# A change to a kernel

A Trainium2 kernel in raw Bass. Each change is traced through the code before it is run; then its result is given, and at the end why.

## The inputs

From the reference program:

~~~python
D_MODEL = 1024
BATCH = 1
SEQ = 256
DEPTH = 2
HEAD_DIM = 64
N_HEADS_A = 4
N_HEADS_B = 4
N_HEADS_C = 4
N_HEADS_D = 4
N_KV_D = 2
DIFF_DIM = HEAD_DIM // 2
IDX_HEADS = 8
IDX_DIM = 64
TOPK_MAX = 256
WINDOW = 128
BLOCK = 128
D_FF = 4 * D_MODEL
D_PLE = 256
ROPE_THETA = 10000.0
EPS = 1e-6
NEG_INF = -1e30
MIX_WIDTH = (N_HEADS_A + N_HEADS_B + N_HEADS_C + N_HEADS_D) * HEAD_DIM
SPLIT_WIDTHS = (
    N_HEADS_A * HEAD_DIM, N_HEADS_A * HEAD_DIM, N_HEADS_A * HEAD_DIM,
    IDX_HEADS * IDX_DIM, IDX_DIM, IDX_HEADS,
    N_HEADS_B * HEAD_DIM, N_HEADS_B * HEAD_DIM, N_HEADS_B * HEAD_DIM,
    N_HEADS_B,
    N_HEADS_C * HEAD_DIM, N_HEADS_C * HEAD_DIM, N_HEADS_C * HEAD_DIM,
    N_HEADS_D * HEAD_DIM, N_KV_D * HEAD_DIM, N_KV_D * HEAD_DIM,
)
D_IN = sum(SPLIT_WIDTHS)
D_MIX = D_MODEL
A_DIM = D_MIX // 4
A_GROUPS = 4
A_CHUNK = 128
B_HEAD_DIM = 128
B_DIM = D_MIX // 2
B_HEADS = B_DIM // B_HEAD_DIM
B_CONV = 4
B_CHUNK = 64
C_HEAD_DIM = 64
C_QBLOCK = 128
def setup_inputs(seed=0):
    out = dict(first_inputs(seed))
    for name, value in second_inputs(seed + 1).items():
        if name != "x":
            out[name + "_2"] = value
    return out
def setup_inputs(seed=0):
    import zlib
    import numpy as np
    out = dict(_drawn_inputs(seed))
    spreads = {}
    factors = {'lambda_q2': 3.304,
     'a_ln_g_2': 25.028,
     'a_ln_b_2': 28.665,
     'a_bs_2': 7.547,
     'b_norm_g_2': 14.982}
    for name, (base, spread) in spreads.items():
        noise = np.random.default_rng([zlib.crc32(name.encode()), seed]).standard_normal(out[name].shape)
        drawn = base * np.exp(spread * noise) if base else spread * noise
        out[name] = __import__('jax').numpy.asarray(drawn.astype(out[name].dtype))
    for name, factor in factors.items():
        out[name] = (out[name] * factor).astype(out[name].dtype)
    return out
~~~

## The kernel

This version passes the check below. Parts that the changes do not touch are left out, as marked.

~~~python
import math
from contextlib import ExitStack
import numpy as np
import concourse.bass as bass
from concourse import mybir
F32 = mybir.dt.float32
F32R = mybir.dt.float32r
I32 = mybir.dt.int32
U32 = mybir.dt.uint32
ALU = mybir.AluOpType
ACT = mybir.ActivationFunctionType
AX_X = mybir.AxisListType.X
P = 128
D = 1024
S = 256
NTB = S // P
# ... lines 17 to 42 left out
R = 5
H = 4
LEAD = 4
SLOT = 2048
HALF = FF2 // 2
JT = HALF // P
UNITS_E = 6 * KT
assert JT * D == KT * HALF and 16 * HALF == (R + H) * SLOT + 2 * KT * S
# ... lines 51 to 54 left out
def consts():
    i = np.arange(P)
    s_, t_ = i[:, None], i[None, :]
    cols, at = [], {}
    def put(name, a):
        a = np.asarray(a, np.float32).reshape(P, -1)
        at[name] = (sum(c.shape[1] for c in cols), a.shape[1])
        cols.append(a)
    half = HD // 2
# ... lines 64 to 71 left out
    put("nm", np.concatenate([np.zeros((P, P)), causal], 1))
    slide = np.where(i[None, :] > i[:, None], 0.0, BIG)
    put("nm_slide", np.concatenate([slide, causal], 1))
    for tb in range(NTB):
# ... lines 76 to 101 left out
    return np.ascontiguousarray(np.concatenate(cols, 1)), at
class Signal:
    def __init__(self, sem):
        self.sem, self.made, self.seen = sem, 0, {}
# ... lines 106 to 108 left out
def build(nc, at, n_const, const_d, w, out_d):
# ... lines 110 to 112 left out
    def sig(name):
        return Signal(ctx.enter_context(nc.semaphore(name)))
# ... lines 115 to 124 left out
    ring = sb("ring", [P, R, SLOT])
    ring_lo = parts_at("ring_lo", ring_base, 0, [P, R, SLOT])
    ring_hi = sb("ring_hi", [P, H, SLOT], F32R)
# ... lines 128 to 131 left out
    X = sb("X", [P, NTB, D])
# ... lines 133 to 141 left out
    C = sb("C", [P, n_const])
# ... lines 143 to 153 left out
    def c(name):
        o, n = at[name]
        return C[:, o:o + n]
# ... lines 157 to 224 left out
    GAIN8, GAIN_T = ar(o - 4608, P)[0:KT, :], ar(o - 4096, KT)
# ... lines 226 to 308 left out
    x_loaded = [sig("x_loaded0"), sig("x_loaded1")]
    c_loaded = [sig("first_tables_loaded"), sig("tables_loaded")]
    pos_loaded = sig("positions_loaded")
    rows_loaded = sig("rows_loaded")
    gain_loaded, gain_turned = sig("gain_rows_loaded"), sig("gain_column_made")
    x_scaled = [sig("tokens_times_gain0"), sig("tokens_times_gain1")]
    loaded = sig("params_loaded")
    vec_loaded = [sig("vec_loaded0"), sig("vec_loaded1")]
    misc_loaded = sig("misc_loaded")
# ... lines 318 to 323 stand in the diff
    x_full = [sig("x_full0"), sig("x_full1")]
    x_hi = [sig("x_high0"), sig("x_high1")]
    x_taken = [sig("x_taken0"), sig("x_taken1")]
    g_dve, g_act = sig("g_taken_dve"), sig("g_taken_act")
    t_full = [sig("t_full0"), sig("t_full1")]
    t_taken = [sig("t_taken0"), sig("t_taken1")]
    s_ssq, s_rstd, xn_ready = sig("ssq_ready"), sig("rstd_ready"), sig("xn_ready")
    s_ms = sig("ms_ready")
    beta_taken = sig("beta_rows_taken")
# ... lines 333 to 380 left out
    def uses_pieces(W, pieces):
        uses, c0 = [[], []], 0
        for n0, n1 in pieces:
            v = W[:, n0:n1].rearrange("(j k p) n -> j p k n", j=2, p=P)
            for j in range(2):
                uses[j].append((v[j], c0, n1 - n0))
# ... lines 387 to 393 left out
        n = v.shape[1]
        return [[(v[:, k:k + per], None, per)] for k in range(0, n, per)]
    def uses_pair(Wg, Wu, ch):
        g = Wg[:, ch * CH2:(ch + 1) * CH2].rearrange("(j k p) n -> j p k n", j=2, p=P)
        u = Wu[:, ch * CH2:(ch + 1) * CH2].rearrange("(j k p) n -> j p k n", j=2, p=P)
        return [[(g[j], 0, CH2), (u[j], CH2, CH2)] for j in range(2)]
    IN_CHUNKS = [[(A_IQ, A_IK)], [(A_IK, A_IK + 512)], [(A_Q, A_V)], [(A_IK + 512, A_IK + 1024)], [(A_IK + 1024, A_IK + 1536)],
                 [(A_IK + 1536, A_IK + 2048)], [(A_V, A_IQ), (A_IK + 2048, D_IN)]]
    assert sorted(x for ch in IN_CHUNKS for x in ch) == [(0, 512), (512, 768), (768, 1280), (1280, 1792), (1792, 2304), (2304, 2816), (2816, 3328), (3328, D_IN)]
# ... lines 403 to 408 stand in the diff
    for l in range(DEPTH):
        for pieces in IN_CHUNKS:
            TILES += uses_pieces(w["w_in"][l], pieces)
        rows = uses_rows(w["w_out"][l])
        TILES += rows[2:] + rows[:2]
        for n0 in range(0, D_FF, 512):
            TILES += uses_cols(w["w_mlp_up"][l], n0, n0 + 512)
        TILES += uses_rows(w["w_mlp_down"][l])
        TILES += uses_rows(w["w_ple_proj"][l]) + uses_rows(w["w_ple_gate"][l])
# ... lines 418 to 435 left out
    def _(sp):
        def small_parameters():
            def load(dst, src):
                sp.dma_start(dst, src, allow_slow_non_contiguous=True).then_inc(loaded.sem, 16)
            for q, name in enumerate(("lambda_q1", "lambda_k1", "lambda_q2", "lambda_k2")):
# ... lines 441 to 444 left out
            load(p_alog, w["b_a_log_2"].rearrange("l h -> (l h)").partition_broadcast(P))
            load(p_dt, w["b_dt_bias_2"].rearrange("l h -> (l h)").partition_broadcast(P))
            load(p_bn, w["b_norm_g_2"].partition_broadcast(P))
        def later_parameters():
            def load(dst, src):
                sp.dma_start(dst, src, allow_slow_non_contiguous=True).then_inc(loaded.sem, 16)
            load(ALN[:, 0], w["a_ln_g_2"].partition_broadcast(P))
            load(ALN[:, 1], w["a_ln_b_2"].partition_broadcast(P))
            load(RW[:, :, :], w["moe_router_2"][0].rearrange("(k p) e -> p k e", p=P))
# ... lines 454 to 464 stand in the diff
                small_parameters()
            if n == R + 2:
                later_parameters()
            if n == R + 4:
                sp.dma_start(C[:, c1:], const_d[:, c1:]).then_inc(c_loaded[1].sem, 16)
            if n >= R:
                sp.wait_ge(w_used.sem, n - R + 1)
# ... lines 472 to 478 stand in the diff
        def expert(i, e):
            ds = bass.ds(e, 1)
            for j in range(UNITS_E):
                u, c0 = j % KT, HALF * (j // (2 * KT) % 2)
                sp.wait_ge(w_used.sem, i * UNITS_E + (U0 + j - KT + 1))
                if j < 4 * KT:
                    src = (wu if j // KT % 2 else wg)[ds, u * P:(u + 1) * P, c0:c0 + HALF].rearrange("e p n -> p (e n)")
                else:
                    h0 = HALF * (j // KT - 4)
                    src = wd[ds, h0:h0 + HALF, :].rearrange("e (p k) n -> p (e k n)", p=P)[:, u * HALF:(u + 1) * HALF]
                sp.dma_start(e_raw[:, u, :], src).then_inc(e_slot[u].sem, 16)
        sp.wait_ge(w_used.sem, U0)
        with sp.Fori(0, NE) as i:
            expert(i, i)
        sp.wait_ge(m_flag.sem, 1)
        over = sp.value_load(FLAG[0:1, 0:1], min_val=0, max_val=1)
        with sp.If(over > 0):
            with sp.Fori(NE, 2 * NE) as i:
                expert(i, i - NE)
        for q, (tb, cs) in enumerate([(0, slice(0, D)), (1, slice(0, D // 2)), (1, slice(D // 2, D))]):
            sp.wait_ge(f_out.sem, q + 1)
            sp.dma_start(out_d[0, tb * P:(tb + 1) * P, cs], XN[:, tb, cs]).then_inc(out_done.sem, 16)
        sp.wait_ge(out_done.sem, 16 * 3)
# ... lines 502 to 550 left out
    def _(pe):
        n_t, n_x, n_p = [0, 0], [0, 0], [0, 0]
# ... lines 553 to 555 left out
        def weights():
# ... lines 557 to 559 left out
            return n % H, n % R
        def weights_high():
            n = n_use["pe"]
            n_use["pe"] += 1
            pe.wait_ge(w_hi.sem, n + 1)
            return n % H, n % R, n
        def weights_low(slots):
            pe.wait_ge(w_lo.sem, slots[2] + 1)
        def product_high(out, ah, al, bh, bl, start, stop, **kw):
# ... lines 569 to 587 left out
        def chunk_made(banks, by, times=1):
            for e in by:
                made[e] += times
# ... lines 591 to 595 left out
        def transposes(i, pairs, parts=False, act_takes=False, other=False):
# ... lines 597 to 601 left out
            n = n_x if parts else n_p if act_takes else n_t
            n[i] += 1
            t_free[i] = (x_taken[i] if parts else p_taken if act_takes else t_taken[i], n[i])
            last.then_inc((x_full[i] if parts else p_full if act_takes else t_full[i]).sem, 1)
# ... lines 606 to 608 left out
        def token_transposes(src, tb, ready):
            for i in range(2):
                ready(tb)
                transposes(i, [(T[i][:, k * P:(k + 1) * P], src[:, tb, (4 * i + k) * P:(4 * i + k + 1) * P]) for k in range(4)], parts=True)
        def cols_tile(slots, j, tb, width, bank, groups=range(4), product=product, dst=G):
            bh, bl = slot_cols_of(ring_hi, slots[0], width), slot_cols_of(ring_lo, slots[1], width)
# ... lines 615 to 618 left out
            return last
        def rows_tile(slots, m, ah, al, k0, n, tb, out, groups=range(4), product=product):
            bh, bl = slot_rows_of(ring_hi, slots[0], m), slot_rows_of(ring_lo, slots[1], m)
            toks = slice(tb * P, (tb + 1) * P)
            for q in groups:
                k, h = q // 2, q % 2
                cs = slice(h * 512, (h + 1) * 512)
                last = product(out[:, h, :], ah[:, k0 + k, toks], al[:, k0 + k, toks], bh[:, k, cs], bl[:, k, cs],
                               k0 + k == 0, k0 + k == n - 1)
# ... lines 628 to 634 stand in the diff
                    bank_free_t(0)
# ... lines 636 to 643 stand in the diff
            high(0)
# ... lines 645 to 654 stand in the diff
            part(slots[0], 0, 1, range(4), product_of_high_tokens)
            for j in range(ahead, 3):
                last = low(j)
            if slots_per_half == 2:
                last = low(3)
            if slots_per_half == 2:
                last.then_inc(g_half.sem, 1)
            for j in range(LEAD):
                if j == 0:
                    bank_free_t(0)
                if j == slots_per_half:
                    bank_free_t(1)
                banks_free(banks_of(j, 1))
                if j == 2 and slots_per_half == 1:
                    low(3)
                if j == LEAD - 1 and tail:
                    part(slots[j], j, 1, range(1), product)
                    tail()
                    last = part(slots[j], j, 1, range(1, 4), product)
# ... lines 674 to 682 stand in the diff
            banks_free(banks)
            for j in range(2):
                slots = weights()
                for tb in range(NTB):
                    last = cols_tile(slots, j, tb, width, banks[tb], dst=dst)
                last.then_inc(w_used.sem, 1)
            chunk_made(banks, by)
        def tokens_made(by):
            for tb in range(NTB):
                chunk_made([2 * tb, 2 * tb + 1], by)
        def product_rows(ah, al, n_tiles, by, behind, tail, rows_made=None, sums_of=g_of, second_free=None):
            banks_free(range(4))
            for t in range(n_tiles - LEAD):
# ... lines 696 to 707 left out
            for tb in range(NTB):
                for j in range(LEAD):
                    k0 = 2 * (n_tiles - LEAD + j)
                    if tb == 0:
                        if rows_made:
                            rows_made(n_tiles - LEAD + j)
                        slots.append(weights())
                    elif j == LEAD - 1:
                        rows_tile(slots[j], 2, ah, al, k0, 2 * n_tiles, tb, sums_of(tb), range(1))
                        tail()
                    last = rows_tile(slots[j], 2, ah, al, k0, 2 * n_tiles, tb, sums_of(tb), range(1 if tb and j == LEAD - 1 else 0, 4))
                    if tb:
                        last.then_inc(w_used.sem, 1)
                    elif j == LEAD - 1:
                        last.then_inc(g_half.sem, 1)
            tokens_made(by)
        def last_product(src, ready, by, tail):
            def part(slots, j, tb, groups, product):
                return rows_tile(slots, 2, xTh, xTl, 2 * j, KT, tb, g_of(tb), groups, product)
# ... lines 727 to 729 left out
            for j in range(LEAD):
                if j == 2:
                    bank_free_t(1)
                slots.append(weights_high())
                part(slots[j], j, 0, range(4), product_high)
                if j == 2:
                    weights_low(slots[0])
                    part(slots[0], 0, 0, range(4), product_low)
                    token_transposes(src, 1, ready)
            for j in range(1, LEAD):
                weights_low(slots[j])
                last = part(slots[j], j, 0, range(4), product_low)
# ... lines 742 to 745 left out
            for h in range(2):
                for j in range(LEAD):
                    if h and j == 1:
                        tail()
                    last = part(slots[j], j, 1, (h, h + 2), product)
# ... lines 751 to 754 left out
            tokens_made(by)
        def product_tokens(src, ready, by, tail, after_first=None):
            lead(src, ready, lambda slots, j, tb, groups, product: rows_tile(slots, 2, xTh, xTl, 2 * j, KT, tb, g_of(tb), groups, product),
                 lambda j, tb: [2 * tb, 2 * tb + 1], 2, tail, after_first)
            tokens_made(by)
# ... lines 760 to 762 left out
        pe.wait_ge(c_loaded[0].sem, 16)
        for l in range(DEPTH):
            def xn_block(tb):
                pe.wait_ge(xn_ready.sem, xn_ready.next("pe"))
            def x_block(tb):
                pe.wait_ge(d2pe.sem, d2pe.next("pe"))
            def x_raw(tb):
                pe.wait_ge(x_loaded[tb].sem, 16)
            if l == 0:
                pe.wait_ge(gain_loaded.sem, 16)
                pe.transpose(G[:, 1, 0:KT], GAIN8, ident[0:KT, 0:KT]).then_inc(gain_turned.sem, 1)
# ... lines 774 to 780 stand in the diff
            def head_source(q, tb):
                col = QK_COLS[q]
                if isinstance(col, tuple):
                    return IKD[:, {A_IK: 0, D_K: 1, D_K + 64: 2}[col[1]], tb, :]
                return PROJ[:, tb, col:col + P]
            def head_transposes(i, first, n):
                transposes(i, [(T[i][:, k * S + tb * P:k * S + tb * P + P], head_source(first + k, tb)) for k in range(n) for tb in range(NTB)],
                           act_takes=i == 0)
            def rotated_transposes(first, tb, s, bank=None):
# ... lines 790 to 834 left out
            widths = [sum(n1 - n0 for n0, n1 in pieces) for pieces in IN_CHUNKS[5:]]
            def last_columns(j, tb):
                bank = Sp[:, j // 2, :] if tb else G[:, 2 - 2 * (j // 2), :]
                width = widths[j // 2]
                bh, bl = slot_cols_of(ring_hi, last_cols[j][0], width), slot_cols_of(ring_lo, last_cols[j][1], width)
# ... lines 840 to 847 left out
            for j in range(LEAD):
                last_cols.append(weights())
# ... lines 850 to 855 left out
            def masks(u):
# ... lines 857 to 866 left out
                masked.append(u)
            def logits(u):
# ... lines 869 to 876 left out
                if kind == "b":
                    for n, m in enumerate(ORDER):
# ... lines 879 to 882 left out
                for n, m in enumerate(ORDER):
# ... lines 884 to 909 left out
            def output_transposes(tb, half):
# ... lines 911 to 919 left out
                if other:
                    half_taken.append(t_free[0])
# ... lines 922 to 924 left out
            def out_rows(j, tb, groups=range(4)):
                if len(out_slots) == j:
                    out_slots.append(weights())
                bh, bl = slot_rows_of(ring_hi, out_slots[j][0], 2), slot_rows_of(ring_lo, out_slots[j][1], 2)
# ... lines 929 to 996 left out
            token_transposes(XN, 0, xn_block)
# ... lines 998 to 1007 left out
            def hidden_columns(ch, j):
                slots = weights()
                bh, bl = slot_cols_of(ring_hi, slots[0], 512), slot_cols_of(ring_lo, slots[1], 512)
# ... lines 1011 to 1028 left out
            first_cols(XN, xn_block, [512, 512], ("act",), ahead=2)
# ... lines 1030 to 1044 left out
            product_rows(hTh, hTl, 16, ("dve",), (own_embedding,), lambda: token_transposes(X, 0, x_block), hidden_made)
# ... lines 1046 to 1051 left out
            product_tokens(X, x_block, ("act",), lambda: token_transposes(XN, 0, xn_block) if l + 1 < DEPTH else token_transposes(X, 0, x_block), embed_second)
# ... lines 1053 to 1078 left out
        for l in range(DEPTH):
# ... lines 1080 to 1087 left out
            first_cols(X, x_block, [IN2_CHUNKS[i][1] - IN2_CHUNKS[i][0] for i in SEQ2[:2]], ("act",), 1, ("dve", "act"))
            ones = c("upper1")[:, P:2 * P]
            for q, i in enumerate(SEQ2):
                n0, n1 = IN2_CHUNKS[i]
                b = 2 * (q % 2)
                if 1 <= i <= 3:
                    banks_free([b, b + 1])
                    out = G[:, b:b + 2, :].rearrange("p b (m s) -> p (b m) s", m=2)
                    for j in range(2):
                        sh, sl = weights()
                        wh, wl = slot_cols_of(ring_hi, sh, 512), slot_cols_of(ring_lo, sl, 512)
# ... lines 1099 to 1198 left out
            for i in range(8):
                for half, rows in enumerate(HALVES):
# ... lines 1201 to 1254 left out
            token_transposes(XN, 0, xn_block)
# ... lines 1256 to 1259 left out
            if l == 0:
                product_tokens(XN, xn_block, ("dve",), lambda: token_transposes(X, 0, x_block))
            else:
                last_product(XN, xn_block, ("dve",), lambda: token_transposes(X, 0, x_block))
            if l == 0:
# ... lines 1265 to 1269 left out
                def turned_columns(ch, j):
                    slots = weights()
                    bh, bl = slot_cols_of(ring_hi, slots[0], 512), slot_cols_of(ring_lo, slots[1], 512)
# ... lines 1273 to 1290 left out
                first_cols(X, x_block, [512, 512], ())
# ... lines 1292 to 1302 left out
                product_rows(hT2h, hT2l, FT2 // 2, ("dve",), (), lambda: token_transposes(X, 0, x_block), turned_made,
                             lambda tb: G[:, 2:4, :] if tb else Sp, lambda: pe.wait_ge(f_added.sem, 2 * (NCH2 - 2)))
        def route(tb, ks, low):
            toks = slice(tb * P, (tb + 1) * P)
            for k in ks:
                if low:
# ... lines 1309 to 1327 left out
        token_transposes(X, 1, x_half)
        for i in range(2):
            turns(3, Sp[:, 1, :])
            pe.wait_ge(x_hi[i].sem, n_x[i])
# ... lines 1332 to 1344 left out
        def gather_half(bank, half):
            g4 = G[:, bank, :].rearrange("p (k j) -> p k j", k=4)
            for k in range(4):
                cs = slice((4 * half + k) * P, (4 * half + k + 1) * P)
                for tb in range(NTB):
                    last = pe.matmul(g4[:, k, :], X[:, tb, cs], Pm[:, tb, :], start=(tb == 0), stop=(tb == 1))
# ... lines 1351 to 1371 left out
        def expert_pe(i, first=False):
            def columns_e(j):
                pe.wait_ge(w_lo.sem, i * UNITS_E + (U0 + j + 1))
                u, b0 = j % KT, 3 * (j // KT % 2)
                for q, (c0, n) in enumerate(PIECES):
# ... lines 1377 to 1385 left out
            def down_e(hf, c0, c1):
                hi8, lo8 = (a[:, :, :].rearrange("p u n -> p (u n)") for a in (e_hi, e_lo))
                for c_ in range(c0, c1):
# ... lines 1389 to 1448 left out
    def _(act):
        n_t, n_x = [0], [0, 0]
        slot_count = [0] * R
        n_hi = [0]
        def high_parts(upto):
            while n_hi[0] < min(upto, U0):
                n = n_hi[0]
                n_hi[0] += 1
                m = floats_of(TILES[n])
                slot_count[n % R] += 16 * len(TILES[n])
                act.wait_ge(w_in_slot[n % R].sem, slot_count[n % R])
# ... lines 1460 to 1465 stand in the diff
        def full(n, ahead=H - 1):
            met(n, ahead)
            act.wait_ge(w_used.sem, n_use["act"])
        def t1():
            n_t[0] += 1
            act.wait_ge(t_full[1].sem, n_t[0])
        def evac(dst, scale=1.0):
            t1()
            n = dst.free_size()
            nc.scalar.activation(dst, T[1][:, 0:n].rearrange("p (k s) -> p k s", k=dst.shape[1]), ACT.Copy, scale=scale).then_inc(t_taken[1].sem, 1)
        def high_evac(i, dst, bank=None):
            n_x[i] += 1
            act.wait_ge(x_full[i].sem, n_x[i])
            nc.scalar.activation(dst, (T[i] if bank is None else bank)[:, :].rearrange("p (k s) -> p k s", k=dst.shape[1]), ACT.Copy).then_inc(x_hi[i].sem, 1)
# ... lines 1480 to 1494 left out
        def mean_square_of_product(tb, src=G):
            block_sum(tb)
            mean_square(src[:, 2 * tb:2 * tb + 2, :].rearrange("p b n -> p (b n)"), tb)
        def mean_square_of_x(tb):
            act.wait_ge(d2a.sem, d2a.next("act"))
            mean_square(X[:, tb, :], tb)
# ... lines 1501 to 1511 left out
        def heads_evac(dst, bank=T[0], scale=1.0):
            act.wait_ge(p_full.sem, p_full.next("act"))
            n = dst.free_size()
            nc.scalar.activation(dst, bank[:, 0:n].rearrange("p (k s) -> p k s", k=dst.shape[1]), ACT.Copy, scale=scale).then_inc(p_taken.sem, 1)
# ... lines 1516 to 1522 left out
                last = nc.scalar.activation(PROBS[:, u % 2, m, 0:nk], g_map(u, nk)[:, m, :], ACT.Exp,
                                            bias=nmx[:, u % 2, m:m + 1], accum_out=rsum[:, u % 2, m:m + 1])
            last.then_inc(probs.sem, 1)
        def scaled_evac(tb, halves=range(2)):
            for i in halves:
                n_x[i] += 1
                act.wait_ge(x_scaled[i].sem, n_x[i])
                nc.scalar.activation(xTh[:, 4 * i:4 * i + 4, tb * P:(tb + 1) * P], scaled_of(tb, i), ACT.Copy).then_inc(x_hi[i].sem, 1)
# ... lines 1531 to 1544 stand in the diff
                nc.scalar.activation(SH[:, :, :], KK_[:, :, :], ACT.Sin, scale=0.5).then_inc(a2d.sem, 1)
            def columns_taken(i, tb, src):
                c0 = 0
                for n0, n1 in IN_CHUNKS[i]:
                    last = nc.scalar.activation(PROJ[:, tb, n0:n1], src[:, c0:c0 + n1 - n0], ACT.Copy, scale=1.0 if l else rstd[:, tb:tb + 1])
                    c0 += n1 - n0
                last.then_inc(g_act.sem, 1)
            def dots_taken(r):
                act.wait_ge(idx_s.sem, idx_s.next("act"))
# ... lines 1554 to 1560 left out
            def tables():
                if l == 0:
                    act.wait_ge(c_loaded[1].sem, 16)
                nc.scalar.activation(IDR[:, :], ident, ACT.Copy, scale=-BIG)
                nc.scalar.activation(MKC[:, :], c("nm"), ACT.Copy, scale=1.0 / BIG)
                nc.scalar.activation(MKS[:, :], c("nm_slide"), ACT.Copy, scale=1.0 / BIG)
                nc.scalar.activation(NUP[:, 0:P], c("upper1")[:, 0:P], ACT.Copy, scale=-1.0)
                nc.scalar.activation(NUP[:, P:2 * P], c("upper1")[:, 0:P], ACT.Copy, scale=-1.0, bias=1.0)
            for i in range(5):
# ... lines 1570 to 1582 left out
                if i == 2 and l == 0:
                    act.wait_ge(d2a.sem, d2a.next("act"))
                    nc.scalar.activation(RWh, RW[:, :, :], ACT.Copy)
# ... lines 1586 to 1593 left out
            met(0, LEAD)
# ... lines 1595 to 1609 left out
            for u in range(NU):
# ... lines 1611 to 1619 left out
                if u in HIGH_AT:
                    met(1, LEAD)
# ... lines 1622 to 1642 left out
            def hidden_side(ch):
                for m in range(2):
# ... lines 1645 to 1649 left out
                    nc.scalar.activation(HBT[:, ch % 2, 2 * m:2 * m + 2, :], src, ACT.Copy).then_inc(h_side.sem, 1)
            def hidden_high(ch):
                for m in range(2):
                    act.wait_ge(h_made.sem, 2 * (N_HT * l + ch - 2) + m + 1)
                    nc.scalar.activation(hTh[:, 4 * ch + 2 * m:4 * ch + 2 * m + 2, :], HBT[:, ch % 2, 2 * m:2 * m + 2, :], ACT.Copy).then_inc(h_hi.sem, 1)
# ... lines 1655 to 1679 left out
            nc.scalar.activation(PLR[:, 0, :], Sp[:, :, :].rearrange("p b n -> p (b n)"), ACT.Copy).then_inc(a2pe.sem, 1)
            met(1, 3)
            act.wait_ge(w_used.sem, n_use["act"])
            nc.scalar.activation(PLR[:, 1, :], Sp[:, :, :].rearrange("p b n -> p (b n)"), ACT.Copy).then_inc(a2d.sem, 1)
# ... lines 1684 to 1699 left out
        for l in range(DEPTH):
            met(0, LEAD)
# ... lines 1702 to 1720 left out
            def accumulated(tb, lv):
                act.wait_ge(pe2a.sem, pe2a.next("act"))
                if lv == 0:
                    last = nc.scalar.activation(TTN[:, tb, :], G[:, 2 + tb, :], ACT.Copy)
                for part in ((1, 0) if lv < LEVELS - 1 else (0,)) if lv else ():
                    cs = slice(part * 4 * CHUNK, (part + 1) * 4 * CHUNK)
                    last = nc.scalar.activation(halves_of_blocks(TTN[:, tb, cs], lv, 1 - part), halves_of_blocks(G[:, 2 + tb, cs], lv, 1 - part), ACT.Copy)
                last.then_inc(a2pe.sem, 1)
            for q, i in enumerate(SEQ2):
# ... lines 1730 to 1744 left out
                elif i <= 3:
                    nc.scalar.activation(PAD[:, 4 * (i - 1) + 2:4 * i, 3:], G[:, b + 1, :].rearrange("p (m s) -> p m s", m=2), ACT.Copy).then_inc(g_act.sem, 1)
                else:
                    o_ = BA2 + (n0 - 2560)
                    nc.scalar.activation(P2[:, 1, o_:o_ + n1 - n0], G[:, b + 1, 0:n1 - n0], ACT.Copy).then_inc(g_act.sem, 1)
# ... lines 1750 to 1771 left out
            for lv in range(1, LEVELS):
                for tb in range(NTB):
                    accumulated(tb, lv)
                if lv <= NTB:
                    tb = lv - 1
                    t1()
                    for h in range(H2):
                        last = nc.scalar.activation(VB[:, tb * 4 + h, :], T[1][:, h * P:(h + 1) * P], ACT.Copy, scale=BETA[:, tb, h:h + 1])
# ... lines 1780 to 1784 left out
            nc.scalar.activation(WTs[:, :, :, :], Sp[:, :, :].rearrange("p c (i t) -> p c i t", i=8), ACT.Copy).then_inc(a2pe.sem, 1)
# ... lines 1786 to 1798 left out
            met(0, LEAD)
# ... lines 1800 to 1802 left out
            if l == 0:
                met(0, LEAD)
                block_evac(1)
                n_ffn = n_use["act"]
                def low_products(ch):
                    for m in range(2):
# ... lines 1809 to 1812 left out
                        nc.scalar.activation(HBT[:, ch % 2, 2 * m:2 * m + 2, :], ffn_banks(ch, m)[:, :, S:2 * S], ACT.Copy).then_inc(f_side.sem, 1)
                for ch in range(NCH2 + 1):
# ... lines 1815 to 1829 left out
                    if ch > 2:
                        act.wait_ge(f_made.sem, ch - 2)
                        nc.scalar.activation(hT2h[:, 2 * ch - 2:2 * ch, :], HBT2[:, (ch - 1) % 2], ACT.Copy).then_inc(f_hi.sem, 1)
# ... lines 1833 to 1836 left out
        def first_tokens(half):
# ... lines 1838 to 1841 left out
            nc.scalar.activation(xgTh[:, 4 * half:4 * half + 4, :], G[:, 3 + half, :].rearrange("p (k j) -> p k j", k=4), ACT.Copy).then_inc(r_h.sem, 1)
        def gather_act(i):
            act.wait_ge(m_g.sem, i + 1)
            nc.scalar.activation(xgTh[:, :, :], G[:, 0:2, :].rearrange("p b (k j) -> p (b k) j", k=4), ACT.Copy).then_inc(m_ga.sem, 1)
        def result(n):
            act.wait_ge(w_used.sem, n * UNITS_E + U0)
            nc.scalar.activation(YBh[:, :], Sp[:, :, :].rearrange("p b n -> p (b n)"), ACT.Copy).then_inc(m_yh.sem, 1)
        def expert_act(i, first=False):
            def high_part(j):
# ... lines 1851 to 1853 left out
                nc.scalar.activation(e_hi[:, u, :], e_raw[:, u, :], ACT.Copy).then_inc(w_hi.sem, 1)
# ... lines 1855 to 1857 left out
            def hidden_e(hf):
                act.wait_ge(m_tf.sem, i * 2 + (hf + 1))
                src = G[:, 3:6, :].rearrange("p b (q t) -> p (b q) t", q=4)[:, 0:JT, :]
                nc.scalar.activation(hEh[:, hf * JT:(hf + 1) * JT, :], src, ACT.Copy).then_inc(m_th.sem, 1)
# ... lines 1862 to 1892 left out
        for h in range(2):
            nc.scalar.activation(YBh[:, h * 512:(h + 1) * 512], Sp[:, h, :], ACT.Copy).then_inc(z_h.sem, 1)
        for tb in range(NTB):
# ... lines 1896 to 1906 left out
    def _(dve):
        v = nc.vector
        n_t, n_x = [0], [0, 0]
# ... lines 1910 to 1912 left out
        def low_parts(upto):
            while n_lo[0] < min(upto, U0):
                n = n_lo[0]
                n_lo[0] += 1
                dve.wait_ge(w_hi.sem, n + 1)
                cs = slice(0, floats_of(TILES[n]))
                v.tensor_tensor(ring_lo[:, n % R, cs], ring[:, n % R, cs], ring_hi[:, n % H, cs].bitcast(F32), ALU.subtract).then_inc(w_lo.sem, 1)
        def low_half(half):
            n = n_lo[0]
            cs = slice(half * SLOT // 2, (half + 1) * SLOT // 2)
            assert floats_of(TILES[n]) == SLOT
            dve.wait_ge(w_hi.sem, n + 1)
            last = v.tensor_tensor(ring_lo[:, n % R, cs], ring[:, n % R, cs], ring_hi[:, n % H, cs].bitcast(F32), ALU.subtract)
# ... lines 1926 to 1928 left out
        def met(n, ahead=H - 1):
            n_use["dve"] += n
            low_parts(n_use["dve"] + ahead)
        def full(n, ahead=H - 1):
            met(n, ahead)
            dve.wait_ge(w_used.sem, n_use["dve"])
        def low_evac(i, dst, high, bank=None):
            n_x[i] += 1
            dve.wait_ge(x_hi[i].sem, n_x[i])
            v.tensor_tensor(dst, (T[i] if bank is None else bank)[:, :].rearrange("p (k s) -> p k s", k=dst.shape[1]), high.bitcast(F32), ALU.subtract).then_inc(x_taken[i].sem, 1)
# ... lines 1939 to 1950 left out
        def block_evac(tb):
            for i in range(2):
                ks, toks = slice(4 * i, 4 * i + 4), slice(tb * P, (tb + 1) * P)
                low_evac(i, xTl[:, ks, toks], xTh[:, ks, toks])
# ... lines 1955 to 1969 left out
        def g_tokens(tb, src=G):
            return src[:, 2 * tb:2 * tb + 2, :].rearrange("p b n -> p (b n)")
        def normed_product(tb, gain, src=G):
            dve.wait_ge(s_rstd.sem, s_rstd.next("dve"))
            do(v.scalar_tensor_tensor(XN[:, tb, :], g_tokens(tb, src), rstd[:, tb:tb + 1], gain, ALU.mult, ALU.mult), g_dve)
        def added_to_x(tb, s):
            if s is d2pe:
                by_halves(lambda cs: v.tensor_tensor(X[:, tb, cs], X[:, tb, cs], XN[:, tb, cs], ALU.add), s)
            else:
                do(v.tensor_tensor(X[:, tb, :], X[:, tb, :], XN[:, tb, :], ALU.add), s)
        def pre_norm(tb, gain):
            dve.wait_ge(s_rstd.sem, s_rstd.next("dve"))
            by_halves(lambda cs: v.scalar_tensor_tensor(XN[:, tb, cs], X[:, tb, cs], rstd[:, tb:tb + 1], gain[:, cs], ALU.mult, ALU.mult), xn_ready)
# ... lines 1983 to 1993 left out
            low_half(0)
            addend(1)
            added_to_x(1, d2a)
            low_half(1)
            pre_norm(1, gain)
            met(0, 3)
            block_evac(1)
            met(0, 4)
# ... lines 2002 to 2010 stand in the diff
                dve.wait_ge(x_hi[i].sem, n_x[i])
                v.tensor_tensor(xTl[:, ks, toks], scaled_of(tb, i), xTh[:, ks, toks].bitcast(F32), ALU.subtract).then_inc(x_taken[i].sem, 1)
        def angles():
            dve.wait_ge(pos_loaded.sem, 16)
            do(v.tensor_copy(posf, POS[:, :]))
            for tb in range(NTB):
                do(v.tensor_scalar(ANG[:, tb, :], c("inv_freq"), posf[:, tb:tb + 1], None, ALU.mult))
            do(v.tensor_scalar(KK_, ANG, 1.0 / TWO_PI, ROUND, ALU.mult, ALU.add))
# ... lines 2019 to 2041 left out
            do(v.tensor_tensor(lamt[:, 0:2], lamt[:, 2:4], lamt[:, 0:2], ALU.subtract))
            for l in range(DEPTH):
                lam0 = 0.8 - 0.6 * math.exp(-0.3 * l)
                do(v.tensor_scalar(lamt[:, l:l + 1], lamt[:, l:l + 1], lam0, None, ALU.subtract))
                do(v.tensor_scalar(p_sub[:, l, :], p_sub[:, l, :], 1.0 - lam0, None, ALU.mult))
            do(v.tensor_scalar(p_sink, p_sink, -1.0, None, ALU.mult))
        for l in range(DEPTH):
            lsl = slice(4 * l, 4 * l + 4)
            if l == 0:
# ... lines 2051 to 2059 stand in the diff
            def rotate(col, heads, s=None):
                for tb in range(NTB):
                    do(rope(PROJ[:, tb, col:col + heads * 64], RCOS[:, tb, :], RSIN[:, tb, :], heads, 64, ROPE_A, ROPE_B), s if tb else None)
            def add_dots(r, s=None):
                tb, h0, n = DOTS[r]
                sc = NMA[:, tb, 0:P * (tb + 1)]
                dve.wait_ge(idx_taken.sem, len(DOTS) * l + r + 1)
                for h in range(h0, h0 + n):
                    d = dot_map(DOT_R, tb, h) if r < 2 else DOT_LAST[h % 2][:, h // 2 % 2 * 256:][:, 0:256]
                    if h == 0:
                        do(v.scalar_tensor_tensor(sc, d, iws[:, tb, 0:1], c("nm")[:, P * (1 - tb):2 * P], ALU.mult, ALU.subtract))
# ... lines 2071 to 2080 left out
            for i in range(5):
# ... lines 2082 to 2101 left out
                if i == 3 and l == 0:
                    parameters()
                    dve.wait_ge(c_loaded[1].sem, 16)
            add_dots(1, d2a)
            met(0, LEAD)
# ... lines 2107 to 2156 left out
            def low_evac_half(half, tb):
                ks, toks = slice(4 * half, 4 * half + 4), slice(tb * P, (tb + 1) * P)
                low_evac(0, xTl[:, ks, toks], xTh[:, ks, toks], half_bank(tb, half))
            def between(u):
# ... lines 2161 to 2166 left out
                if u in LOW_AT:
                    met(1, LEAD)
# ... lines 2169 to 2174 left out
            for u in range(NU):
# ... lines 2176 to 2185 left out
                if u in LOW_MID:
                    met(1, LEAD)
# ... lines 2188 to 2201 left out
            def hidden_low(ch):
                for m in range(2):
                    dve.wait_ge(h_hi.sem, 2 * (N_HT * l + ch - 2) + m + 1)
                    ks = slice(4 * ch + 2 * m, 4 * ch + 2 * m + 2)
                    v.tensor_tensor(hTl[:, ks, :], HBT[:, ch % 2, 2 * m:2 * m + 2, :], hTh[:, ks, :].bitcast(F32), ALU.subtract).then_inc(h_lo.sem, 1)
            for ch in range(9):
# ... lines 2208 to 2215 left out
                if ch in (1, 2):
                    for j in range(2):
                        ks = slice(4 * ch - 4 + 2 * j, 4 * ch - 2 + 2 * j)
                        low_evac(j, hTl[:, ks, :], hTh[:, ks, :])
# ... lines 2220 to 2263 left out
        def post_norm(f_of, ready, dst, s, gains_no, s_out=d2p, s_back=p2d, between=None, quarter=False):
            for tb in range(NTB):
                if tb and quarter:
                    ready(tb)
                    do(v.scalar_tensor_tensor(XN[:, tb, 512:], X[:, tb, 512:], ALPHA, f_of(tb)[:, 512:], ALU.mult, ALU.add), g_dve)
# ... lines 2269 to 2271 left out
                else:
                    ready(tb)
                    do(v.scalar_tensor_tensor(XN[:, tb, :], X[:, tb, :], ALPHA, f_of(tb), ALU.mult, ALU.add), g_dve if s is d2pe else None)
# ... lines 2275 to 2285 left out
                if tb == 0 and s is d2pe:
# ... lines 2287 to 2289 left out
                    if quarter:
                        dve.wait_ge(g_quarter.sem, 1)
                        do(v.scalar_tensor_tensor(XN[:, 1, 0:512], X[:, 1, 0:512], ALPHA, f_of(1)[:, 0:512], ALU.mult, ALU.add))
# ... lines 2293 to 2296 left out
        for l in range(DEPTH):
# ... lines 2298 to 2300 left out
            met(0, LEAD)
# ... lines 2302 to 2304 left out
            def dilated_masked(u):
                nk = P * (u + 1)
                nm = c(f"nm_dil{u}").unsqueeze(1)
                dve.wait_ge(scores.sem, scores.next("dve"))
                if u == 0:
                    for k in range(2):
                        do(v.scalar_tensor_tensor(L2[:, 0, 2 * k:2 * k + 2, 0:nk], T[k][:, 0:2 * nk].rearrange("p (m s) -> p m s", m=2), HD ** -0.5,
                                                  nm.to_broadcast([P, 2, nk]), ALU.mult, ALU.subtract), taken if k else None)
                else:
                    do(v.scalar_tensor_tensor(L2[:, 1, :, 0:nk], G[:, 0:2, :].rearrange("p b (m s) -> p (b m) s", m=2), HD ** -0.5,
                                              nm.to_broadcast([P, 4, nk]), ALU.mult, ALU.subtract), taken)
# ... lines 2316 to 2351 left out
            for q, i in enumerate(SEQ2):
# ... lines 2353 to 2501 left out
            met(0, LEAD)
            met(4, 0)
            if l == 0:
                post_norm(g_tokens, block_sum, X, d2pe, 2 * DEPTH + 2 * l + 1)
            else:
                post_norm(g_tokens, block_sum, X, d2pe, 2 * DEPTH + 2 * l + 1, r_ms, r_root, route_tables, True)
            vec_free.append(d2pe.made)
            if l == 0:
                block_evac(1)
                met(0, LEAD)
                for ch in range(NCH2 + 1):
                    ks = slice(2 * ch - 2, 2 * ch)
# ... lines 2514 to 2526 left out
                    if ch in (1, 2):
                        low_evac(ch - 1, hT2l[:, ks, :], hT2h[:, ks, :])
# ... lines 2529 to 2533 left out
                    if ch > 2:
                        dve.wait_ge(f_hi.sem, ch - 2)
                        v.tensor_tensor(hT2l[:, ks, :], HBT2[:, (ch - 1) % 2], hT2h[:, ks, :].bitcast(F32), ALU.subtract).then_inc(f_lo.sem, 1)
                met(FT2 // 2, 0)
                post_norm(lambda tb: g_tokens(tb, G if tb else Sp), block_sum, X, d2pe, 2 * DEPTH + 2 * l + 2)
                vec_free.append(d2pe.made)
# ... lines 2540 to 2598 left out
        def expert_dve(i, first=False):
            def low_part(j):
                u = j % KT
                dve.wait_ge(w_hi.sem, i * UNITS_E + (U0 + j + 1))
# ... lines 2603 to 2609 left out
            def hidden_e(hf):
                dve.wait_ge(m_th.sem, i * 2 + (hf + 1))
                src = G[:, 3:6, :].rearrange("p b (q t) -> p (b q) t", q=4)[:, 0:JT, :]
                ks = slice(hf * JT, (hf + 1) * JT)
                v.tensor_tensor(hEl[:, ks, :], src, hEh[:, ks, :].bitcast(F32), ALU.subtract).then_inc(m_tt.sem, 1)
# ... lines 2615 to 2659 left out
        for tb in range(NTB):
            do(v.scalar_tensor_tensor(ACC[:, tb, :], X[:, tb, :], ALPHA, ACC[:, tb, :], ALU.mult, ALU.add))
# ... lines 2662 to 2675 left out
        for tb in range(NTB):
# ... lines 2677 to 2688 left out
    def _(pool):
        g = nc.gpsimd
        def load(dst, src, s=loaded):
# ... lines 2692 to 2712 left out
        def asked(dst, src, n, s_in=d2p, s_out=p2d):
# ... lines 2714 to 2728 left out
        pool.wait_ge(c_loaded[0].sem, 16)
        rms()
        pool.wait_ge(w_used.sem, LEAD)
        gains(0, "norm_post_mix", 0)
        for l in range(DEPTH):
# ... lines 2734 to 2741 left out
            def sliding(tb):
                rotated(D_Q, 4, 64, tb)
                rotated(D_K, 2, 64, tb)
                for q, col in enumerate((D_K, D_K + 64)):
# ... lines 2746 to 2768 left out
            gains(1, *(("norm_pre_mix", l + 1) if l + 1 < DEPTH else ("ln1_b_2", 0)))
            if l == DEPTH - 1:
                load(WSA, w["a_ws_2"][0].rearrange("g t s -> t g s"), misc_loaded)
        for l in range(DEPTH):
# ... lines 2773 to 2793 left out
            if l == DEPTH - 1:
                for tb in range(NTB):
                    pool.dma_start(rows_d[tb * P:(tb + 1) * P, :], X[:, tb, :]).then_inc(x_stored.sem, 16)
# ... lines 2797 to 2814 left out
        for tb in range(NTB):
# ... lines 2816 to 2819 left out
_INS = ["x", "p", "positions", "w_in", "b_forget", "lambda_q1", "lambda_k1", "lambda_q2", "lambda_k2", "diff_subln",
        "sinks", "w_out", "norm_pre_mix", "norm_post_mix", "norm_pre_mlp", "norm_post_mlp", "w_mlp_up", "w_mlp_down",
# ... lines 2822 to 2824 left out
def kernel(**inputs):
# ... lines 2826 to 2828 left out
    table, at = consts()
# ... lines 2830 to 2835 left out
    const_d = nc.dram_tensor("shape_tables", table.shape, F32, kind="ExternalInput").ap()
    out_d = nc.dram_tensor("out", (1, S, D), F32, kind="ExternalOutput").ap()
    build(nc, at, table.shape[1], const_d, w, out_d)
    r = _run(nc, [arrays], core_ids=[0])
    return r.results[0]["out"]
~~~

## The check

Each version is built for the chip and then run in the instruction-level simulator with its race detector on. The run must end, and the outputs must be finite and agree with the reference within bounds. A version can fail by a data race, a semaphore race, a deadlock, NaN or inf, wrong values, a read of memory that it has not written, or a refusal by the build. The simulator fills memory that was never written with NaN and refuses most reads of bytes that still belong to an earlier tile.

## Change 1, to the kernel above

~~~diff
--- before.py
+++ after.py
@@ -318,6 +318,8 @@
     misc_used = sig("misc_used")
     w_in_slot = [Signal(ctx.enter_context(nc.semaphore(f"w_in_slot{i}"))) for i in range(R)]
     w_hi, w_lo = sig("w_high_part"), sig("w_low_part")
+    w_hi_half = sig("first_slots_first_half_high")
+    w_in_half = [sig("first_half_of_slot0"), sig("first_half_of_slot1")]
     w_used = sig("w_used")
     g_half = sig("g_first_half")
     g_quarter = sig("g_second_block_first_columns")
@@ -403,6 +405,7 @@
     IN2_CHUNKS = [(0, 512), (512, 1024), (1024, 1536), (1536, 2048), (2048, 2560), (2560, 2824), (2824, D_IN2)]
     SEQ2 = [0, 5, 2, 1, 3, 6, 4]
     HALVES = [slice(0, CHUNK), slice(CHUNK, P)]
+    PAIRS_OF_4 = [slice(0, 2), slice(2, 4)]
     def halves_of_blocks(a, lv, half):
         return a.rearrange("p (b w s) -> p b w s", w=2, s=1 << lv)[:, :, half, :]
     TILES = []
@@ -454,11 +457,9 @@
             sp.dma_start(TAPS, w["conv_w_2"].rearrange("l j (b p) -> (l j b) p", p=P)).then_inc(rows_loaded.sem, 16)
             sp.dma_start(ABS, w["a_bs_2"].rearrange("l g t -> (l g) t")).then_inc(rows_loaded.sem, 16)
         c1 = at["nm"][0]
-        sp.dma_start(C[:, 0:c1], const_d[:, 0:c1]).then_inc(c_loaded[0].sem, 16)
-        sp.dma_start(GAIN8, w["norm_pre_mix"][0].rearrange("(k p) -> k p", p=P)).then_inc(gain_loaded.sem, 16)
         sp.dma_start(X[:, 0, :], w["x"][0, 0:P, :]).then_inc(x_loaded[0].sem, 16)
         for n, use in enumerate(TILES):
-            if n == LEAD:
+            if n == LEAD - 1:
                 sp.dma_start(X[:, 1, :], w["x"][0, P:S, :]).then_inc(x_loaded[1].sem, 16)
                 sp.dma_start(POS[:, :], w["positions"][0].rearrange("(t p) -> p t", p=P), allow_slow_non_contiguous=True).then_inc(pos_loaded.sem, 16)
             if n == R:
@@ -472,7 +473,11 @@
             width = sum(x[2] for x in use)
             for src, c0, m in use:
                 dst = slot_rows_of(ring, n % R, m) if c0 is None else slot_cols_of(ring, n % R, width)[:, :, c0:c0 + m]
-                sp.dma_start(dst, src).then_inc(w_in_slot[n % R].sem, 16)
+                if n < 2:
+                    for half, ks in enumerate(PAIRS_OF_4):
+                        sp.dma_start(dst[:, ks], src[:, ks]).then_inc(w_in_slot[n].sem if half else w_in_half[n].sem, 16)
+                else:
+                    sp.dma_start(dst, src).then_inc(w_in_slot[n % R].sem, 16)
         wg = w["moe_w_gate_2"][0]
         wu = w["moe_w_up_2"][0]
         wd = w["moe_w_down_2"][0]
@@ -628,7 +633,7 @@
             return last
         def g_of(tb):
             return G[:, 2 * tb:2 * tb + 2, :]
-        def lead(src, ready, part, banks_of, slots_per_half, tail, after_first=None, ahead=1):
+        def lead(src, ready, part, banks_of, slots_per_half, tail, after_first=None, ahead=1, opening=False):
             slots = []
             def high(j):
                 if j == 0:
@@ -636,8 +641,14 @@
                 if j == slots_per_half:
                     bank_free_t(1)
                 banks_free(banks_of(j, 0))
-                slots.append(weights_high())
-                part(slots[j], j, 0, range(4), product_high)
+                if opening and j < 2:
+                    pe.wait_ge(w_hi_half.sem, j + 1)
+                    part((j, j), j, 0, range(2), product_high)
+                    slots.append(weights_high())
+                    part(slots[j], j, 0, range(2, 4), product_high)
+                else:
+                    slots.append(weights_high())
+                    part(slots[j], j, 0, range(4), product_high)
             def low(j):
                 weights_low(slots[j])
                 return part(slots[j], j, 0, range(4), product_low)
@@ -645,10 +656,16 @@
             if after_first:
                 after_first()
             high(1)
-            high(2)
-            for j in range(ahead):
-                low(j)
-            token_transposes(src, 1, ready)
+            if opening:
+                low(0)
+                token_transposes(src, 1, ready)
+                high(2)
+                low(1)
+            else:
+                high(2)
+                for j in range(ahead):
+                    low(j)
+                token_transposes(src, 1, ready)
             high(3)
             banks_free(banks_of(0, 1))
             pe.wait_ge(x_hi[0].sem, n_x[0])
@@ -674,9 +691,9 @@
                 else:
                     last = part(slots[j], j, 1, range(4), product if j else product_of_low_tokens)
                 last.then_inc(w_used.sem, 1)
-        def first_cols(src, ready, widths, by, times=1, by2=None, ahead=1):
+        def first_cols(src, ready, widths, by, times=1, by2=None, ahead=1, opening=False):
             lead(src, ready, lambda slots, j, tb, groups, product: cols_tile(slots, j % 2, tb, widths[j // 2], 2 * (j // 2) + tb, groups, product),
-                 lambda j, tb: [2 * (j // 2) + tb], 1, None, None, ahead)
+                 lambda j, tb: [2 * (j // 2) + tb], 1, None, None, ahead, opening)
             for q in range(2):
                 chunk_made([2 * q, 2 * q + 1], by2 if q and by2 else by, times)
         def chunk_cols(width, banks, by, dst=G):
@@ -774,7 +791,7 @@
                 turns(6, G[:, 3, :])
                 token_transposes(X, 0, x_raw)
                 turns(14, G[:, 3, :])
-                first_cols(X, x_raw, [512, 512], ("act",), NTB, ahead=2)
+                first_cols(X, x_raw, [512, 512], ("act",), NTB, ahead=2, opening=True)
             else:
                 first_cols(XN, xn_block, [512, 512], ("act",), NTB, ahead=2)
             sp2 = Sp[:, :, :].rearrange("p b n -> p (b n)")
@@ -1460,6 +1477,14 @@
                 if n >= H:
                     act.wait_ge(w_used.sem, n - H + 1)
                 nc.scalar.activation(ring_hi[:, n % H, 0:m], ring[:, n % R, 0:m], ACT.Copy).then_inc(w_hi.sem, 1)
+        def high_halves():
+            n = n_hi[0]
+            n_hi[0] += 1
+            slot_count[n] += 16
+            for half in range(2):
+                cs = slice(half * SLOT // 2, (half + 1) * SLOT // 2)
+                act.wait_ge(w_in_slot[n].sem if half else w_in_half[n].sem, 16)
+                nc.scalar.activation(ring_hi[:, n, cs], ring[:, n, cs], ACT.Copy).then_inc(w_hi.sem if half else w_hi_half.sem, 1)
         def met(n, ahead=H - 1):
             n_use["act"] += n
             high_parts(n_use["act"] + ahead)
@@ -1531,14 +1556,18 @@
         def first_square(tb):
             act.wait_ge(x_loaded[tb].sem, 16)
             nc.scalar.activation(JUNK[:, tb, :], X[:, tb, :], ACT.Square, scale=D ** -0.5, accum_out=ssq[:, tb:tb + 1]).then_inc(s_ssq.sem, 1)
+        c1 = at["nm"][0]
+        act.dma_start(C[:, 0:c1], const_d[:, 0:c1]).then_inc(c_loaded[0].sem, 16)
+        act.dma_start(GAIN8, w["norm_pre_mix"][0].rearrange("(k p) -> k p", p=P)).then_inc(gain_loaded.sem, 16)
         for l in range(DEPTH):
             if l == 0:
                 scaled_evac(0, [0])
-                high_parts(1)
+                high_halves()
                 scaled_evac(0, [1])
+                high_halves()
                 high_parts(LEAD)
+                scaled_evac(1)
                 first_square(0)
-                scaled_evac(1)
                 first_square(1)
                 act.wait_ge(d2a.sem, d2a.next("act"))
                 nc.scalar.activation(SN[:, :, :], KK_[:, :, :], ACT.Sin)
@@ -2002,9 +2031,10 @@
         dve.wait_ge(c_loaded[0].sem, 16)
         def gained(tb):
             for i in range(2):
-                dve.wait_ge(x_full[i].sem, n_x[i] + 1)
+                dve.wait_ge(x_full[i].sem, tb + 1)
                 v.tensor_tensor(scaled_of(tb, i), T[i][:, :].rearrange("p (k s) -> p k s", k=4),
                                 GAIN_T[:, 4 * i:4 * i + 4].unsqueeze(2).to_broadcast([P, 4, P]), ALU.mult).then_inc(x_scaled[i].sem, 1)
+        def gained_low(tb):
             for i in range(2):
                 ks, toks = slice(4 * i, 4 * i + 4), slice(tb * P, (tb + 1) * P)
                 n_x[i] += 1
@@ -2051,9 +2081,12 @@
                 dve.wait_ge(gain_turned.sem, 1)
                 do(v.tensor_copy(GAIN_T, G[:, 1, 0:KT]))
                 gained(0)
+                gained_low(0)
                 s_rstd.next("dve", NTB)
+                low_parts(2)
+                gained(1)
                 low_parts(LEAD - 1)
-                gained(1)
+                gained_low(1)
                 low_parts(LEAD)
                 angles()
                 rotations()
~~~

### Trace

1. The diff, in order.
   - New semaphores: `w_hi_half`, `w_in_half[0..1]`.
   - New constant `PAIRS_OF_4`.
   - SP loses the DMAs of `C[:, 0:c1]` and `GAIN8`. `X[:, 1]` and `POS` are issued at n = 3 instead of 4.
   - Tiles 0 and 1 are loaded as two DMAs each.
   - `lead`/`first_cols` gain `opening`: half-slot waits in `high(0)` and `high(1)`, and the order low(0), transposes 1, high(2), low(1).
   - ACT gains `high_halves`, issues the two moved DMAs, and runs `first_square(0)` after `scaled_evac(1)`.
   - DVE splits `gained` into `gained` and `gained_low`, and runs `low_parts(2)` and `gained(1)` earlier.

2. Shapes of the split load. `IN_CHUNKS[0]` is `[(A_IQ, A_IK)]`, one piece. The assert's list and the `[512, 512]` widths make it 512 wide. TILES 0 and 1 are its two j halves, each with one use, k = 4 and 4 * 512 = 2048 = SLOT floats. `dst[:, ks]` and `src[:, ks]` are both [128, 2, 512]. The first pair covers floats 0:1024 of the slot, exactly the `cs` of half 0 in `high_halves`. No byte is left unloaded.

3. Counts on the slot semaphores. `w_in_half[n]` gets one 16, met by the wait for 16. `w_in_slot[n]` gets 16 from the second half. Do later totals drift? `slot_count[n] += 16` equals the former 16 * len(TILES[n]) = 16, so tile 5 waits for 16 plus its own. Tile 5's DMA follows `sp.wait_ge(w_used.sem, n - R + 1)`, here 1, and that increment follows PE's use of slot 0, which follows both ACT copies. Two DMAs in flight never share one of these semaphores, so no wait can be met by another's partial increments.

4. ACT numbering. The two `high_halves()` calls take n = 0 and 1, give `w_hi_half` 1, 2 and `w_hi` 1, 2. `high_parts(LEAD)` takes n = 2, 3 and gives 3, 4; `n >= H` is false for both. `ring_hi[:, n, cs]` is slot n % H for n < 2.

5. Does `w_hi` = n+1 cover the first half too? `ring_lo` is built at `ring_base`, so DVE's subtraction appears to overwrite `ring` in place; it must follow both ACT reads. The increment rides on the second activation, and the first was issued before it on ACT. The Trainium skill's PSUM page describes ScalarE's queue as strict FIFO with updates on instruction completion, so the second's completion comes after the first's. DVE's `dve.wait_ge(w_hi.sem, n + 1)` therefore orders both halves and both DMAs.

6. PE in `high(0)`: `bank_free_t(0)` waits for x_taken[0] ≥ 1, so xTh and xTl of k 0..3, block 0, exist. Then `w_hi_half` ≥ 1 and groups 0..1 from slot (0, 0), reading `ring_hi` only at k = 0, 1 if `product_high` uses the high weights, as its place before `weights_low` implies; its body is left out. `weights_high()` then waits for `w_hi` ≥ 1, returns (0, 0, 0), and groups 2..3 follow. `high(1)` has j = slots_per_half = 1, waits for x_taken[1] ≥ 1, then `w_hi_half` ≥ 2 and `w_hi` ≥ 2. The pair (j, j) has two entries; the lambda's `cols_tile` uses only indices 0 and 1. `slots` has length j + 1 when `slots[j]` is read after the append.

7. Is an accumulation group broken by splitting or reordering? high(0), high(1), low(0), low(1) all target bank 2*(0)+0 = 0; high(2) and high(3) target bank 2. The start flag belongs to the first k of j = 0, still issued first. The `cols_tile` body is left out, but the sibling `rows_tile` derives start from k, not from the position in `groups`. low(0) before high(2) touches a different bank. Each product occurs once: low(0), low(1) in the opening, `for j in range(ahead, 3)` gives low(2), and `if j == 2 and slots_per_half == 1` gives low(3).

8. Could the new order deadlock? Values by engine:
   - PE: transposes 0; high(0), high(1); low(0) needs `w_lo` ≥ 1; transposes 1; high(2) `w_hi` ≥ 3; low(1) `w_lo` ≥ 2; high(3) `w_hi` ≥ 4; then x_hi[0] ≥ 2.
   - DVE: gain copy, `gained(0)`, `gained_low(0)`, `low_parts(2)` needing `w_hi` 1, 2; `gained(1)` needing x_full ≥ 2; `low_parts(3)`; `gained_low(1)` needing x_hi ≥ 2; `low_parts(4)`.
   - ACT: x_scaled[0] ≥ 1, halves of 0, x_scaled[1] ≥ 1, halves of 1, tiles 2 and 3, then x_scaled ≥ 2.

   The risky edge is transposes 1 behind low(0), since `gained(1)` waits for those transposes. `low_parts(2)` stands ahead of `gained(1)` and supplies `w_lo` 1 and 2. ACT reaches tiles 2 and 3 without anything from block 1. SP has no wait before n = 5. Every edge points back to finished work.

9. T banks. PE's second transposes overwrite T[0] and T[1]; DVE read them in `gained(0)`. The `bank_free_t` waits in high(0) and high(1), for x_taken ≥ 1 from `gained_low(0)`, come after those reads. `gained(1)` waits `tb + 1` = 2 on x_full, the same number as the old `n_x[i] + 1`. `gained_low` advances `n_x[i]` to 1 and then 2, matching x_hi.

10. `scaled_of(1, i)` is written earlier relative to ACT. ACT has read `scaled_of(0, i)` by x_hi[i] ≥ 1, and DVE's own reads in `gained_low(0)` come before the x_taken that PE waits for ahead of transposes 1, whose x_full `gained(1)` waits for. Even a shared buffer would be covered.

11. Moved DMAs. ACT issues them before any wait; ACT is a legal HWDGE issuer. PE waits for `c_loaded[0]` and `gain_loaded`, DVE and Pool for `c_loaded[0]`. ACT itself reads `ident` in `tables()` after only `c_loaded[1]`; the earlier x_scaled wait comes from DVE behind `dve.wait_ge(c_loaded[0].sem, 16)`, which closes that. `c1` is redefined in ACT's body before use, and SP keeps its own.

12. `first_square(0)` is later. Formerly it preceded x_hi = 2, hence DVE's `angles()`; now JUNK[:, 0] may be written while `angles()` runs. Do ANG, posf or KK_ share those bytes? Their placement is left out. `first_square(1)` already ran unordered with `angles()`, for JUNK[:, 1] only, so block 0 rests on unseen lines. Its consumer, rms on Pool, gates nothing PE, DVE or ACT needs before it: ACT's next waits are x_loaded[1] in `first_square(1)` and then d2a from `angles()`, which waits only for `pos_loaded`.

13. X block 1 at n = 3 is covered by `x_raw` and `first_square(1)`. Three more semaphores is small; the total cannot be formed.

14. Weighing. No printed line yields a race, a wrong count or a cycle. The riskiest new access is PE's read of half of `ring_hi` slot 0 or 1, closed by `pe.wait_ge(w_hi_half.sem, j + 1)` together with the `w_in_half` wait on ACT. The residual risk is an overlap of JUNK[:, 0] with the angle tables, in lines not printed. The forecast is a pass.

Verdict before the run: it passes the check (chance of passing: 82 in 100).

### Result

The version passed the check. It also gave the right result on a Trainium2 chip.

## Why change 1 passed

A near version failed with a semaphore race:

~~~text
SemaphoreRace: Activation (I-10862) waits for semaphore $115 w_in_slot0 >= 16, which can be met by SP (I-78) (incremented it to 16) and also by SP (I-79) (incremented it to 32): on hardware the wait may pass after either.
~~~

From that version to this one:

~~~diff
--- before.py
+++ after.py
@@ -320,4 +320,5 @@
     w_hi, w_lo = sig("w_high_part"), sig("w_low_part")
     w_hi_half = sig("first_slots_first_half_high")
+    w_in_half = [sig("first_half_of_slot0"), sig("first_half_of_slot1")]
     w_used = sig("w_used")
     g_half = sig("g_first_half")
@@ -474,6 +475,6 @@
                 dst = slot_rows_of(ring, n % R, m) if c0 is None else slot_cols_of(ring, n % R, width)[:, :, c0:c0 + m]
                 if n < 2:
-                    for ks in PAIRS_OF_4:
-                        sp.dma_start(dst[:, ks], src[:, ks]).then_inc(w_in_slot[n % R].sem, 16)
+                    for half, ks in enumerate(PAIRS_OF_4):
+                        sp.dma_start(dst[:, ks], src[:, ks]).then_inc(w_in_slot[n].sem if half else w_in_half[n].sem, 16)
                 else:
                     sp.dma_start(dst, src).then_inc(w_in_slot[n % R].sem, 16)
@@ -643,6 +644,4 @@
                 if opening and j < 2:
                     pe.wait_ge(w_hi_half.sem, j + 1)
-                    if j:
-                        pe.wait_ge(x_hi[1].sem, 1)
                     part((j, j), j, 0, range(2), product_high)
                     slots.append(weights_high())
@@ -1482,8 +1481,8 @@
             n = n_hi[0]
             n_hi[0] += 1
+            slot_count[n] += 16
             for half in range(2):
                 cs = slice(half * SLOT // 2, (half + 1) * SLOT // 2)
-                slot_count[n] += 16
-                act.wait_ge(w_in_slot[n].sem, slot_count[n])
+                act.wait_ge(w_in_slot[n].sem if half else w_in_half[n].sem, 16)
                 nc.scalar.activation(ring_hi[:, n, cs], ring[:, n, cs], ACT.Copy).then_inc(w_hi.sem if half else w_hi_half.sem, 1)
         def met(n, ahead=H - 1):
~~~

The likeliest place to break was the split load of tiles 0 and 1. Each slot now receives two DMAs, and ACT copies the first half while the second may still be in flight. What keeps it right is a separate semaphore per half: SP signals `w_in_slot[n].sem if half else w_in_half[n].sem`, and ACT waits for 16 on the matching one, so each wait has exactly one DMA that can meet it.

The near version put both DMAs on `w_in_slot[n % R]` and waited for 16, then 32. The message names that: the wait for `w_in_slot0 >= 16` "can be met by SP (I-78) ... and also by SP (I-79)". The Trainium skill's DMA page gives the rule: two DMAs in flight on one semaphore can fill each other's count, because each of up to 16 engines adds its own 1, so 16 does not show that the first half has landed.

Later totals agree. `slot_count[n] += 16` once per tile matches the single 16 now posted to `w_in_slot[n]`. Tile 5 reuses slot 0 only after `sp.wait_ge(w_used.sem, n - R + 1)`, that is, 1.

The near version also had `pe.wait_ge(x_hi[1].sem, 1)`; the message does not concern it.

The trace in hindsight. The forecast was right, and step 3 decided it: one DMA per count on `w_in_half[n]` and `w_in_slot[n]`. Step 5 cites ScalarE's strict FIFO and completion updates, which the PSUM page states. One sentence of step 3 is too wide: "Two DMAs in flight never share one of these semaphores" holds for tiles 0 and 1, but the last entry of `IN_CHUNKS` has two pieces, so each of its tiles puts two DMAs on one `w_in_slot`. That is harmless, because `slot_count[n % R] += 16 * len(TILES[n])` makes ACT wait for the total of both. Step 6 rests on the left-out body of `product_high`, step 7 on that of `cols_tile`, and step 12 on the unseen places of JUNK and the angle tables. The pass settles for the simulator that these give no race and no wrong value. The chip run gave the right result too, which shows no fault there but does not prove the unseen placement.

To carry over. When one load is split into several DMAs so that a consumer can start on the first part, check that each part which is waited for separately has its own semaphore, unless every increment that its wait does not count is ordered after that wait or after the increments that it counts, and that the running count of the old one still matches what it receives.
